# A change to a kernel

A Trainium2 kernel in raw Bass. Each change is traced through the code before it is run; then its result is given, and at the end why.

## The inputs

From the reference program:

~~~python
D_MODEL = 1024
BATCH = 1
SEQ = 256
DEPTH = 1
N_META = 16
CHUNK = 128
Q_BLOCK = 128
PAD = CHUNK - N_META
D_SSD = 2 * D_MODEL
SSD_HEAD_DIM = 64
H_SSD = D_SSD // SSD_HEAD_DIM
SSD_GROUPS = 4
D_STATE = 128
CONV_K = 4
CONV_DIM = D_SSD + 2 * SSD_GROUPS * D_STATE
H_ATT = 16
ATT_HEAD_DIM = 64
D_ATT = H_ATT * ATT_HEAD_DIM
N_COLS = D_SSD + CONV_DIM + H_SSD + D_ATT + 3 * D_ATT + H_ATT + 2 * D_MODEL
EPS = 1e-6
DEPTH_2 = 2
CONV_CH = 512
N_HEADS = 8
HEAD_DIM = 64
ATTN_CH = N_HEADS * HEAD_DIM
D_MIX = CONV_CH + ATTN_CH
D_IN = 2 * CONV_CH + 3 * ATTN_CH
CONV_K_2 = 31
GRID_W = 64
WIN_R = 8
WIN_C = 16
Q_CB = 16
N_CB = GRID_W // Q_CB
BAND_C = Q_CB + WIN_C
D_FF = 2816
N_EXPERTS = 8
TOP_K = 2
D_FF_EXPERT = 3584
MOE_BLK = 128
N_DENSE = (DEPTH_2 + 1) // 2
N_MOE = DEPTH_2 // 2
D_PLE = 256
LN_EPS = 1e-5
DEEPNORM_ALPHA = (2.0 * DEPTH_2) ** 0.25
DEEPNORM_BETA = (8.0 * DEPTH_2) ** -0.25
_drawn_inputs = setup_inputs
def setup_inputs(seed=0):
    out = dict(first_inputs(seed))
    for name, value in second_inputs(seed + 1).items():
        if name != "x":
            out[name + "_2"] = value
    return out
def setup_inputs(seed=0):
    import zlib
    import numpy as np
    out = dict(_drawn_inputs(seed))
    spreads = {}
    factors = {'b_in_2': 5.729,
     'conv_b_2': 5.953,
     'conv_ln_g_2': 7.331,
     'conv_ln_b_2': 14.11,
     'rpb_2': 64.0,
     'ple_gate_b_2': 25.535,
     'b_out_2': 3.403}
    for name, (base, spread) in spreads.items():
        noise = np.random.default_rng([zlib.crc32(name.encode()), seed]).standard_normal(out[name].shape)
        drawn = base * np.exp(spread * noise) if base else spread * noise
        out[name] = __import__('jax').numpy.asarray(drawn.astype(out[name].dtype))
    for name, factor in factors.items():
        out[name] = (out[name] * factor).astype(out[name].dtype)
    return out
~~~

## The kernel

This version passes the check below. Parts that the changes do not touch are left out, as marked.

~~~python
from contextlib import ExitStack
import numpy as np
import concourse.bass as bass
from concourse import mybir
ALU = mybir.AluOpType
ACT = mybir.ActivationFunctionType
AX = mybir.AxisListType
F32 = mybir.dt.float32
I32 = mybir.dt.int32
F32R = mybir.dt.float32r
P = 128
D = 1024
KT = D // P
SEQ, META = 256, 16
# ... lines 15 to 20 left out
H_ATT = 16
# ... lines 22 to 24 left out
D_FF, D_FFE, N_EXP, D_PLE = 2816, 3584, 8, 256
FF_TILES = D_FF // P
FF_STEPS = FF_TILES // 2
E_STEPS = D_FFE // 512
# ... lines 29 to 32 left out
HALF, QUARTER = P // 2, P // 4
HEAVY_RANKS, SMALL_RANKS, MAX_TRIPS = (1, 2, 0), (4, 3, 5, 6), 6
N_SMALL = len(SMALL_RANKS)
TILED = tuple(2 if rank == 3 else 4 for rank in SMALL_RANKS)
MID_STEPS, HEAVY_STEPS, SMALL_STEPS = 2 * E_STEPS, 3 * E_STEPS, N_SMALL * E_STEPS
LATE_RING, LATE_HI, LOOK = 9, 4, 3
TRIP = LATE_RING * -(-E_CHUNKS // LATE_RING)
ROW_64, ROW_3, ROW_QUARTERS, SPARE_ROW = 3 * P, 3 * P + HALF, 4 * P, 4 * P + 3 * QUARTER
# ... lines 41 to 48 stand in the diff
XBC_CHUNKS, Z_FIRST, GATE_FIRST, WPS_FIRST = 12, 12, 20, 24
L1_FIRST, L1_SPLIT = 32, 20
WPA_FIRST, WO_FIRST = 52, 56
XBC_HI_SLOTS, L1_HI_SLOTS = 3, 2
# ... lines 53 to 59 stand in the diff
LAYER_CHUNKS, CONV_AT, MIX_AT, GATE_AT = 21, 10, 13, 17
SHIFTS, TAP_STEPS = 4, 8
STACK_W = SEQ + 4 * (TAP_STEPS - 1)
UP_W = 288
FF_ORDER = [c for s in range(FF_STEPS) for c in [("w1", s), ("w3", s)] + ([("w2", s - 1)] if s else [])]
# ... lines 65 to 67 left out
LAYER_FIRST = (L1_CHUNKS, L1_CHUNKS + LAYER_CHUNKS + 3 * FF_STEPS)
FF_FIRST = L1_CHUNKS + LAYER_CHUNKS
FIRST_SLOT = N_DENSE % RING
# ... lines 71 to 77 stand in the diff
V_TAP, TAPS = V_RT + KT * N_EXP, 32
V_SM = V_TAP + 2 * TAPS
V_ALL = V_SM + KT * 48
# ... lines 81 to 98 left out
def _merged_order():
    small = []
# ... lines 101 to 105 left out
    heavy = []
# ... lines 107 to 113 left out
    order, small, ahead = [], iter(small), 0
# ... lines 115 to 129 left out
ORDER = _merged_order()
AT = {part: m for m, part in enumerate(ORDER)}
STATIC = len(ORDER)
TURN_AT = [AT["small", t, 3] + 1 for t in range(SMALL_STEPS)]
HEAVY_TURN_AT = [AT["heavy", u + 1, 0] if u < MID_STEPS else AT["heavy", u, 3] + 2 for u in range(HEAVY_STEPS)]
GATHERS = ((ROW_QUARTERS, P), (0, P), (ROW_64, P), (2 * P, P))
# ... lines 136 to 139 left out
def _hi_slots():
    used, slots = [-1, -2, -3, -3], {}
    for m in HEAVY:
# ... lines 143 to 145 left out
        else:
            s = min((0, 2), key=lambda n: max(used[n:n + 2]))
# ... lines 148 to 160 stand in the diff
def in_expert(j, c):
    return (4 + 6 * (j - 1) + c if j else c) if c < 4 else min(4 + 6 * j + c, E_CHUNKS - 6 + c)
# ... lines 163 to 193 left out
class Count:
    def __init__(self, sem, base=0):
        self.sem, self.n, self.base = sem, 0, base
    def on(self, ins, by=1):
        ins.then_inc(self.sem, by)
        self.n += by
# ... lines 200 to 206 stand in the diff
            return ctx.enter_context(nc.semaphore(name))
        def count(name):
# ... lines 209 to 211 left out
        cst = sb("cst", [P, C_ALL])
        vec_at = -(-nc.sbuf_base // 32) * 32
        vec = sb("vec", [P, V_ALL])
        sr = sb("sr", [P, R_ALL])
        row_at = -(-nc.sbuf_base // 32) * 32
        row = sb("row", [P, 6, D])
        bvr_at = -(-nc.sbuf_base // 32) * 32
        bvr = sb("bvr", [P, 2, 512])
# ... lines 220 to 235 left out
        pair_room = sb("pair_room", [P, 2 * P])
        picked = sb("picked", [P, 2 * H_ATT], F32R)
        ncR = sb("ncR", [P, L], F32R)
        ncT = ncR[:, :].bitcast(F32)
# ... lines 240 to 249 left out
        vix = sb("vix", [P, 2])
        g12 = sb("g12", [P, 2, 2])
# ... lines 252 to 261 stand in the diff
        plan_i = sb("plan_i", [P, ID_TRIPS + 1], I32)
        arena_at = -(-nc.sbuf_base // 32) * 32
        arena = sb("arena", [P, 27840])
        def at(off, *shape):
            n = int(np.prod(shape))
            v = arena[:, off:off + n]
            if len(shape) == 2:
                return v.rearrange("p (a b) -> p a b", a=shape[0])
            return v
# ... lines 271 to 290 left out
        cc, rdiag = at(9792, 4, SEQ), at(24064, 2, P)
        k2, q2, v2 = at(10816, 4, SEQ), at(11840, N_HEADS, SEQ), at(26624, 2, 512)
        sc2, p2T, o2 = at(13888, 3, SEQ), at(14656, 2, SEQ), at(15168, 2, 512)
        tb = at(16384, N_HEADS, 6 * GRID_W)
# ... lines 295 to 302 stand in the diff
        quarters_x, halves_x = at(1024, KT, P), at(0, KT, P)
        loop_x, squared = at(2560, KT, HALF), at(8448, 2, D)
        hT_small = [bvr[:, n, 0:SEQ] for n in range(2)]
        hT_64 = at(20736, 2, P)
# ... lines 307 to 352 left out
        ident = cst[:, C_ID:C_ID + P]
# ... lines 354 to 358 left out
        iota = cst[:, C_IOTA:C_IOTA + P]
# ... lines 360 to 368 left out
        ps = [ctx.enter_context(nc.psum_tensor(f"bank{b}", [P, 512], F32)) for b in range(8)]
        def many(ap, n, axis=-1):
            axis = axis % (len(ap.shape) + 1)
            a = ap.unsqueeze(axis)
            shape = list(a.shape)
            shape[axis] = n
            return a.to_broadcast(shape)
        TILE_COLS = [slice(META, META + P), slice(META + P, L), slice(0, META)]
# ... lines 377 to 384 stand in the diff
            sem("tb_in"), sem("pT_in"), sem("ident_stk_in"), sem("values_in"), sem("stored"))
        act, dve = count("act_step"), count("dve_step")
        S = {n: count(n) for n in (
# ... lines 388 to 394 left out
            "ln_done hT_ps hT_done p_ps p_act p_dve dw_ps conv_ready vv_ps vv_done cn_done cq_done cv_ps "
# ... lines 396 to 402 stand in the diff
            if isinstance(value, int):
                assert value >= 0
                if value == 0:
                    return
            eng.wait_ge(S[name].sem, value + S[name].base)
# ... lines 408 to 425 left out
        def late_count(m):
            k, first = m // LATE_RING, PLACE_ORDER[m % LATE_RING]
# ... lines 428 to 449 left out
        def _(sp):
            sp.dma_start(h[:, 0, :], x[0:P, :]).then_inc(ld_x, 16)
            sp.dma_start(h[:, 1, :], x[P:2 * P, :]).then_inc(x_in, 16)
            sp.dma_start(ring[:, 0, :], w_dense[0]).then_inc(ready[0], 16)
            sp.wait_ge(ld_vec, 16)
            sp.wait_ge(ld_cst, 16)
# ... lines 456 to 471 left out
            wait(sp, "router_done", 1)
# ... lines 473 to 490 left out
            wait(sp, "router_done", 2)
            trips = sp.value_load(plan_i[0:1, ID_TRIPS:ID_TRIPS + 1], min_val=1, max_val=MAX_TRIPS)
            with sp.Fori(0, trips) as t:
                e = sp.value_load(plan_i[0:1, bass.ds(t, 1)], min_val=0, max_val=N_EXP - 1)
                for c in range(E_CHUNKS):
                    sp.wait_ge(chunks_used.sem, t * TRIP + (N_DENSE + STATIC - LATE_RING + c + 1))
# ... lines 497 to 505 left out
        def _(pool):
            def load_row(name, index, turn=0):
                s = ROWS_OF[name]
                pool.dma_start(row[:, s, :], rows[index:index + 1, :].to_broadcast([P, D])).then_inc(row_in[s], 16)
# ... lines 510 to 517 left out
            pool.dma_start(bvr[:, :, :], bv.to_broadcast([P, 2, 512])).then_inc(values_in, 16)
# ... lines 519 to 548 left out
            pool.wait_ge(chunks_used.sem, L1_FIRST)
# ... lines 550 to 558 stand in the diff
                pool.dma_start(vm_spread[16 * e:16 * e + META, :, HD * e:HD * e + HD],
# ... lines 560 to 569 left out
            def residual(i):
                pool.wait_ge(row_in[ROWS_OF["b_out"]], 16 * (i + 2) - 16)
                for j in range(2):
                    S["ple_done"].on(pool.tensor_scalar(pre[j], h[:, j, :], ALPHA, None, ALU.mult))
                    pool.wait_ge(S["ple_done"].sem, S["ple_done"].n)
                    S["ple_done"].on(pool.tensor_tensor(pre[j], pre[j], row[:, ROWS_OF["b_out"], :], ALU.add))
            def embed(i):
                for j in range(2):
                    wait(pool, "ple_act", 8 * i + 4 + 2 * j + 2)
                    if i:
                        pool.wait_ge(chunks_used.sem, N_DENSE + EMBED_AT[3 * j])
                    S["ple_done"].on(pool.tensor_tensor(fe[:, j, :], fe[:, j, :], ppx[:, j, :], ALU.mult))
                    if i:
                        pool.wait_ge(chunks_used.sem, N_DENSE + EMBED_AT[3 * j + 1])
                    pool.wait_ge(S["ple_done"].sem, S["ple_done"].n)
                    S["ple_done"].on(pool.tensor_scalar(ppx[:, j, :], h[:, j, :], ALPHA, None, ALU.mult))
                    if i:
                        pool.wait_ge(chunks_used.sem, N_DENSE + EMBED_AT[3 * j + 2])
                    pool.wait_ge(S["ple_done"].sem, S["ple_done"].n)
                    S["ple_done"].on(pool.tensor_tensor(fe[:, j, :], fe[:, j, :], ppx[:, j, :], ALU.add))
            for i in range(2):
# ... lines 591 to 601 left out
                pool.dma_start(tb, tbias[i]).then_inc(tb_in, 16)
# ... lines 603 to 617 left out
                embed(i)
# ... lines 619 to 654 stand in the diff
        def _(pe):
# ... lines 656 to 682 left out
            def split_l1(k):
                c = taken[0]
                if c:
                    wait(pe, "w_lo", c + 2)
                return split_chunk(c, l1_hi(c), k)
            def split_features(n_tiles, bank, cols, free, done, after=None):
                for f in range(n_tiles):
# ... lines 690 to 692 left out
                    t, cs = slice((f % 2) * P, (f % 2 + 1) * P), slice(*cols)
                    if taken[0] == 1:
                        wait(pe, "w_hi", f + 1)
# ... lines 696 to 699 left out
                        wait(pe, "w_lo", f + 1)
                        for k in range(KT):
                            ins = mm(out_, wr[:, k, t], uTh[:, k, cs], start=False, stop=k == KT - 1,
                                     skip_group_check=True)
# ... lines 704 to 753 left out
            for n, t in enumerate((0, 2, 1)):
                wait(pe, "hn_ready", n + 1)
                for k in range(KT):
                    rows = hn[:, t, k * P:(k + 1) * P] if t < 2 else hnm[0:META, k * P:(k + 1) * P]
# ... lines 758 to 781 left out
            def cumulate():
# ... lines 783 to 788 left out
                pe.matmul(ps[6][0:META, 64:96], triu[0:META, 0:META], ad[2], start=True, stop=True,
                          skip_group_check=True)
                pe.matmul(ps[6][:, 96:128], ones[0:META, :], ad[2], start=True, stop=True, skip_group_check=True)
                pe.matmul(ps[6][:, 128:160], ones, ad[0], start=True, stop=True, skip_group_check=True)
                for j in range(2):
                    pe.matmul(ps[7][0:H_SSD, P * j:P * j + P], ad[j], triu, start=True, stop=True,
                              skip_group_check=True)
# ... lines 796 to 1068 left out
            def layer(i):
# ... lines 1070 to 1256 left out
                wait(pe, "places", 1)
# ... lines 1258 to 1267 left out
            for m, (kind, s) in enumerate(FF_ORDER):
                assert taken[0] == FF_FIRST + m
                wait(pe, "w_lo", FF_RESTS + m + 1)
# ... lines 1271 to 1294 left out
                else:
                    bank, free, done = (0, "f_sl", "f1_ps") if kind == "w1" else (2, "f_hid", "f3_ps")
# ... lines 1297 to 1307 left out
            def late_split(m, k):
                wait(pe, "w_lo", MOE_RESTS + HEAVY_NO[m] + 1)
# ... lines 1310 to 1313 left out
            def half_columns(n, width):
                return slice(n * width, (n + 1) * width)
            def tiled_product(n_tiles, out_, x, w, start, stop):
                rows_, width = P // n_tiles, w.shape[1] // n_tiles
                for n in range(n_tiles):
                    ins = mm(out_[rows_ * n:rows_ * n + rows_, :], x, w[:, half_columns(n, width)], start=start, stop=stop,
                             skip_group_check=True)
                return ins
            def gather_list(width):
                for k in range(KT):
                    bank, at_ = (6 + k // 4, k % 4 * P) if width == P else (6, k * HALF)
# ... lines 1325 to 1348 left out
            def static_small(m, t, c):
# ... lines 1350 to 1355 left out
                        wait(pe, "p_xa", EVICTED[l])
                elif c == 4:
# ... lines 1358 to 1363 stand in the diff
                else:
                    small_second(TILED[l], hT_small[t % 2], late_whole(m, 2), j, c - 4)
            def heavy_first(m, u, c):
                d = u - MID_STEPS
                if c == 0:
                    wait(pe, "b_sl", u)
                    if u % E_STEPS == 0 and d < 0:
                        wait(pe, "m_xgv", 2 * (u // E_STEPS) + 2)
                    if d == 0:
# ... lines 1373 to 1378 stand in the diff
                    wait(pe, "b_lo", u)
                x = (xgT, xgR) if d < 0 else big_x
# ... lines 1381 to 1392 left out
            def heavy_second(m, u, half):
                (e, j), d = divmod(u, E_STEPS), u - MID_STEPS
                if half == 0:
                    wait(pe, "b_lo", u + 1)
# ... lines 1397 to 1402 stand in the diff
                    for c in range(2):
                        cs = half_columns(c, 512)
                        ins = split_product(ps[2 + c][:, :], (hidE[:, 2 * half + k, :], hidR[:, 2 * half + k, :]),
                                            (wh[:, k, cs], wr[:, k, cs]), first and k == 0, last and k == 1)
# ... lines 1407 to 1414 left out
            def turn_heavy(u):
                wait(pe, "b_hid", u + 1)
                for b in range(4):
                    ins = pe.transpose(ps[1][:, b * P:(b + 1) * P], hid[:, b * P:(b + 1) * P], ident)
                S["b_tr"].on(ins)
                if u >= MID_STEPS:
                    wait(pe, "b_hid64", u - MID_STEPS + 1)
# ... lines 1422 to 1427 stand in the diff
                elif c < 4:
                    heavy_first(m, step, c)
                else:
                    heavy_second(m, step, c - 4)
# ... lines 1432 to 1435 left out
                if m in GATHER_AT:
                    g = GATHER_AT.index(m)
                    wait(pe, "x_sel", g + 1)
# ... lines 1439 to 1444 left out
                    else:
                        wait(pe, "places", 3)
                    gather_list(GATHERS[g][1])
# ... lines 1448 to 1456 stand in the diff
            wait(pe, "b_hT64", E_STEPS)
# ... lines 1458 to 1463 stand in the diff
                        wait(pe, "s_hT", step)
                        if j == 0:
                            wait(pe, "p_xa", t + (EVICTED[1] + 1))
                    elif c == 4:
                        wait(pe, "s_hT", step + 1)
                        if j == 0:
                            wait(pe, "s_y", t + (N_SMALL + 1))
# ... lines 1471 to 1476 left out
                    if (j, c) == (0, 3):
# ... lines 1478 to 1489 stand in the diff
            def fin(ins):
                act.on(ins)
                a.wait_ge(act.sem, act.n)
            a.dma_start(hm[0:META, :], meta).then_inc(ld_meta, 16)
            a.dma_start(ident, consts[:, C_ID:C_ID + P]).then_inc(ident_stk_in, 16)
            a.dma_start(vec[:, :], vecs).then_inc(ld_vec, 16)
            a.dma_start(cst[:, C_TO:C_ALL], consts[:, C_TO:C_ALL]).then_inc(ld_cst, 16)
            a.dma_start(sr[:, :], srow.to_broadcast([P, R_ALL])).then_inc(ld_small, 16)
            a.wait_ge(dve.sem, 1)
            a.activation(sp2[:, 0, 0:1], neg_half[:, :], ACT.Square)
            for n, t in enumerate((2, 0, 1)):
                a.wait_ge((ld_x, x_in, ld_meta)[t], 16)
# ... lines 1502 to 1506 left out
            a.wait_ge(ld_vec, 16)
# ... lines 1508 to 1513 left out
            def round_l1(c):
                first, slots = (0, XBC_HI_SLOTS) if c < Z_FIRST else (Z_FIRST, L1_HI_SLOTS)
# ... lines 1516 to 1527 left out
            a.wait_ge(ld_small, 16)
# ... lines 1529 to 1888 left out
            wait(a, "m_g", 1)
# ... lines 1890 to 1896 left out
            wait(a, "m_xgv", 2)
            def finished(kind, step, c):
                a.wait_ge(chunks_used.sem, N_DENSE + AT[kind, step, c] + 1)
# ... lines 1900 to 1921 left out
            def copy_list(g):
                wait(a, "p_g", g + 1)
                name, x = (("p_xa", quarters_x), ("b_xa", big_x[0]), ("p_xa", halves_x))[g]
                for n in range(2):
                    S[name].on(a.activation(x[:, 4 * n:4 * n + 4, :], ps[6 + n][:, :].rearrange("p (k n) -> p k n", k=4),
# ... lines 1927 to 1934 stand in the diff
                    if m == AT["small", t, 3] + 1:
                        finished("small", t, 3)
                        silu_small(t, TILED[t // E_STEPS])
# ... lines 1938 to 1965 left out
            wait(a, "router_done", 2)
            trips = a.value_load(plan_i[0:1, ID_TRIPS:ID_TRIPS + 1], min_val=1, max_val=MAX_TRIPS)
            with a.Fori(0, trips) as t:
                wait(a, "p_g", t + (len(GATHERS) + 1))
                S["p_xa"].on(a.activation(loop_x, ps[6][:, :].rearrange("p (k n) -> p k n", k=KT), ACT.Copy))
                for j in range(E_STEPS):
                    step = t * E_STEPS + (SMALL_STEPS + j)
                    a.wait_ge(chunks_used.sem, t * TRIP + (N_DENSE + STATIC + LOOP_AT[j, 3] + 1))
# ... lines 1974 to 1980 stand in the diff
                S["squares"].on(a.activation(squared[:, j, :], fe[:, j, :], ACT.Square, bias=nmax[:, j:j + 1],
                                             accum_out=ss[:, j:j + 1]))
        @block.vector
        def _(v):
            def fin(ins):
                dve.on(ins)
                v.wait_ge(dve.sem, dve.n)
# ... lines 1988 to 2006 left out
            v.wait_ge(ld_vec, 16)
            def rest_dense(c, hi, n_rounded):
                wait(v, "w_hi", n_rounded)
                s = c % RING
                S["w_lo"].on(v.tensor_tensor(wrest[:, s, :], ring[:, s, :], hi.bitcast(F32), ALU.subtract))
# ... lines 2012 to 2018 stand in the diff
            S["small_split"].on(v.tensor_tensor(wsm_lo[:, :, :], vec[:, V_SM:V_SM + KT * 48].rearrange("p (k n) -> p k n", k=KT),
                                                wsm_hi[:, :, :].bitcast(F32), ALU.subtract))
# ... lines 2021 to 2024 left out
            for f in range(2):
                wait(v, "w_hi", f + 1)
                S["w_lo"].on(v.tensor_tensor(feature(wrest[:, 0, :], f), feature(ring[:, 0, :], f),
                                             feature(l1_hi(0), f).bitcast(F32), ALU.subtract))
            v.wait_ge(ld_small, 16)
# ... lines 2030 to 2098 left out
                S["m_ready"].on(v.tensor_tensor(d3, d3, many(ps[2][:, j * P:(j + 1) * P], GH, 1), ALU.mult))
# ... lines 2100 to 2267 left out
                S["w_lo"].on(v.tensor_tensor(pTR[:, :, :], pTs[:, :, :], pTH[:, :, :].bitcast(F32), ALU.subtract))
# ... lines 2269 to 2490 left out
                    S["w_lo"].on(v.tensor_tensor(wrest[:, last, x], ring[:, last, x], hi[:, x], ALU.subtract))
# ... lines 2492 to 2528 left out
                S["w_lo"].on(v.tensor_tensor(late_rest(n), late_raw(n), late_hi(n).bitcast(F32), ALU.subtract))
# ... lines 2530 to 2552 left out
            S["router_done"].on(v.tensor_copy(plan_i[:, ID_RANK:ID_TRIPS], id_of[:, 0:N_EXP - 1]))
# ... lines 2554 to 2556 left out
            def last_norm(g, b):
# ... lines 2558 to 2565 left out
                    S["sums_in"].on(v.tensor_scalar(nmax[:, t:t + 1], rs[:, 2 * t:2 * t + 1], -1.0 / D, None, ALU.mult))
                def spread(t):
                    wait(v, "squares", t + 1)
# ... lines 2569 to 2583 left out
            def rest_gathered(i, bank):
                for b in range(2):
                    x = slice(4 * b, 4 * b + 4)
                    wait(v, "m_xga", 2 * i + b + 1)
                    S["m_xgv"].on(v.tensor_tensor(xgR[:, x, :],
                                                  ps[bank + b][:, :].rearrange("p (k n) -> p k n", k=4), xgT[:, x, :].bitcast(F32),
                                                  ALU.subtract))
# ... lines 2591 to 2635 left out
            def choose(g):
                first, width = GATHERS[g]
                if g:
                    wait(v, "p_g", g)
                else:
                    wait(v, "m_g", 1)
# ... lines 2642 to 2649 left out
            def list_loop():
# ... lines 2651 to 2662 left out
                S["router_done"].on(v.tensor_copy(plan_i[:, ID_TRIPS:ID_TRIPS + 1], n_over[:, :]))
            choose(0)
            def combination():
                wait(v, "r_e", 1)
# ... lines 2667 to 2686 stand in the diff
                wait(v, "s_sl", t + 1)
                wait(v, "s_tr", t)
# ... lines 2689 to 2699 left out
            def rest_hid(u):
                wait(v, "b_hi", u + 1)
                S["b_lo"].on(v.tensor_tensor(hidR[:, :, :], ps[1][:, :].rearrange("p (k n) -> p k n", k=4),
# ... lines 2703 to 2710 stand in the diff
                for c in range(2):
                    S["b_y"].on(v.tensor_copy(y_big[:, 512 * c:512 * c + 512], ps[2 + c][:, :]))
                wait(v, "ple_done", 20)
                S["b_whole"].on(v.tensor_copy(y_64, ps[7][:, :]))
            for m in range(STATIC + 1):
# ... lines 2716 to 2718 left out
                for u in range(HEAVY_STEPS):
                    if m == AT["heavy", u, 3] + 1:
                        gate_heavy(u)
                        if u >= MID_STEPS:
                            gate_64(u - MID_STEPS)
                    if m == HEAVY_TURN_AT[u] + 1:
                        rest_hid(u)
# ... lines 2726 to 2733 stand in the diff
                        wait(v, "b_xa", n + 1)
# ... lines 2735 to 2745 left out
                if b in HEAVY_NO and b >= AHEAD:
                    wait(v, "w_hi", MOE_ROUNDED + HEAVY_NO[b] + 1)
                    S["w_lo"].on(v.tensor_tensor(late_rest(b), late_raw(b), late_hi(b).bitcast(F32), ALU.subtract))
# ... lines 2749 to 2753 left out
                if m == CHOSEN_AT:
# ... lines 2755 to 2791 stand in the diff
    n = w.shape[1] // 256
# ... lines 2793 to 2814 left out
def _constants():
# ... lines 2816 to 2821 left out
    c[:, C_NEG:C_NEG + P] = np.where(t[None, :] > t[:, None], NEG, 0.0)
# ... lines 2823 to 2828 stand in the diff
    return c
def _bias_layout(rpb):
# ... lines 2831 to 2835 left out
    parts = []
# ... lines 2837 to 2842 left out
def _lay_out(i):
# ... lines 2844 to 2859 left out
    for n in range(2):
# ... lines 2861 to 2865 left out
        if n == 0:
            w1, w3, w2 = _features(f("ffn_w1_2")[0]), _features(f("ffn_w3_2")[0]), _rows(f("ffn_w2_2")[0])
            parts = {"w1": w1, "w3": w3, "w2": w2}
# ... lines 2869 to 2884 left out
    small = np.concatenate([dt, fr], axis=1)
# ... lines 2886 to 2890 left out
    rows = [f("gate_bias")[0, :D], f("gate_bias")[0, D:], f("norm_post")[0], f("ln_in_g_2"), f("ln_in_b_2")]
# ... lines 2892 to 2915 left out
~~~

## The check

Each version is built for the chip and then run in the instruction-level simulator with its race detector on. The run must end, and the outputs must be finite and agree with the reference within bounds. A version can fail by a data race, a semaphore race, a deadlock, NaN or inf, wrong values, a read of memory that it has not written, or a refusal by the build. The simulator fills memory that was never written with NaN and refuses most reads of bytes that still belong to an earlier tile. The race detector takes semaphore waits and drains, with what follows from them, as order. Queue order serves between TensorE's matmuls and transposes, except in the row-tile case below; on another engine it does not order a compute instruction's write after an earlier compute instruction's read, whatever the distance. It also counts as data races, when nothing orders them, two engines on one PSUM bank and 32-partition quadrant, reads included; two matmuls from different row tiles of one tiling mode into one bank and quadrant; and two Pool instructions in which different Q7 cores both read or both write the same 16 partitions, the cores being counted from each operand's start partition. A wait on an engine's compute instruction covers its earlier compute instructions. Most reads of SBUF or PSUM bytes last written under another tensor's name are refused, padding included.

## Change 1, to the kernel above

~~~diff
--- before.py
+++ after.py
@@ -41,8 +41,6 @@
 EXTRA_ROW = SPARE_ROW + HALF
 FIRST_ROW = tuple(ROW_3 if rank == 3 else ROW_QUARTERS + QUARTER * (rank - 4) for rank in SMALL_RANKS)
 ID_LOOP, ID_RANK, ID_TRIPS = 0, MAX_TRIPS, MAX_TRIPS + N_EXP - 1
-Y_ROWS = EXTRA_ROW + (MAX_TRIPS - 1) * HALF
-ZEROED = 16 * ((Y_ROWS - SPARE_ROW) // P)
 HI_SLOTS = 6
 FF_HI_SLOTS = 3
 FF_EARLY, FF_LO_EARLY = 3, 2
@@ -53,7 +51,7 @@
 L1_SPLITS = 61
 START_FILL = 12
 AHEAD = 4
-EMBED_AT = (78, 86, 94, 102, 110, 117)
+EMBED_AT = (66, 74, 82, 90, 98, 105)
 LISTED_AT, CHOSEN_AT, PLACES_AT = 24, 30, 36
 FIRST_LOAD, HEAVY_LOAD, BIG_LOAD, SMALL_LOAD, PACE = 36, 30, 49, {2: 20, 4: 12}, 24
 PROJ_CHUNKS, MIX_CHUNKS, GATE_CHUNKS, ROW_CHUNKS = 11, 4, 4, 4
@@ -71,7 +69,8 @@
 PLACE_ORDER = (0, 1, 6, 7, 2, 3, 4, 5, 8)
 C_ID, C_TO, C_ST, C_NEG, C_IOTA, C_WIN, C_TOM = 0, 128, 384, 512, 640, 768, 832
 C_PAIR = C_TOM + L
-C_ALL = C_PAIR + 2 * H_ATT
+C_ROW = C_PAIR + 2 * H_ATT
+C_ALL = C_ROW + 3
 V_PRE, V_CW, V_CB, V_SN, V_L = 0, 8, 104, 128, 144
 VL_BG, VL_BA, VL_BK, VL_BQ, VL_CB, VL_G, VL_B, VL_N = 0, 4, 8, 12, 16, 20, 24, 28
 V_RT = V_L + 2 * VL_N
@@ -148,13 +147,22 @@
             slots[m], used[s:s + 2] = (s, max(used[s:s + 2]) + 1), [m, m]
     return slots
 HI_SLOT = _hi_slots()
-Y_DONE = sorted([(AT["heavy", E_STEPS * e + E_STEPS - 1, 5], "heavy", e) for e in range(3)]
-                + [(AT["small", E_STEPS * l + E_STEPS - 1, 5], "small", l) for l in range(N_SMALL)])
-Y_PARTS = [TILED[n] if kind == "small" else 3 if n == 2 else 1 for _, kind, n in Y_DONE]
-Y_STORES = sum(Y_PARTS)
-def stored_by(kind, n):
-    k = [part[1:] for part in Y_DONE].index((kind, n))
-    return ZEROED + 16 * sum(Y_PARTS[:k + 1])
+def _last(kind, n):
+    return AT[kind, E_STEPS * n + E_STEPS - 1, 5]
+BIG_DONE = _last("heavy", 2)
+COMBINED = (("heavy", 0, EMBED_AT[-1] + 4, (EMBED_AT[-1] + 5, EMBED_AT[-1] + 9)),
+            ("small", 0, _last("small", 0) - 2, (_last("small", 0) + 2, _last("small", 0) + 4)),
+            ("heavy", 1, _last("heavy", 1) - 2, (_last("heavy", 1) + 4, _last("heavy", 1) + 8)),
+            ("small", 1, _last("small", 1) - 4, tuple(_last("small", 1) + 1 + r for r in range(4))),
+            ("small", 2, _last("small", 2) - 4, tuple(_last("small", 2) + 1 + r for r in range(4))))
+ROUNDS = [(m, kind, n, r, len(at)) for kind, n, _, at in COMBINED for r, m in enumerate(at)]
+assert [part[0] for part in ROUNDS] == sorted(part[0] for part in ROUNDS)
+assert _last("heavy", 0) < ROUNDS[0][0] and ROUNDS[3][0] + 1 < AT["heavy", MID_STEPS, 0]
+assert ROUNDS[5][0] < AT["heavy", MID_STEPS, 4] and ROUNDS[9][0] < AT["small", 2 * E_STEPS, 4]
+assert ROUNDS[13][0] < AT["small", 3 * E_STEPS, 4] and BIG_DONE + 3 < STATIC
+N_ROUNDS, N_PICKED = len(ROUNDS), len(COMBINED)
+def rounds_of(kind, n):
+    return 1 + max(k for k, part in enumerate(ROUNDS) if part[1:3] == (kind, n))
 LOOP_ORDER = [part for j in range(E_STEPS) for part in [(j, c) for c in range(4)] + ([(j - 1, 4), (j - 1, 5)] if j else [])]
 LOOP_ORDER += [(E_STEPS - 1, 4), (E_STEPS - 1, 5)]
 LOOP_AT = {part: n for n, part in enumerate(LOOP_ORDER)}
@@ -200,7 +208,6 @@
         return ins
 def build(nc, x, meta, consts, vecs, srow, rows, bv, tbias, pT, w_dense, w_moe, out):
     with ExitStack() as ctx:
-        y_rows = nc.dram_tensor("y_rows", (Y_ROWS, D), F32).ap()
         def sb(name, shape, dt=F32):
             return ctx.enter_context(nc.sbuf_tensor(name, shape, dt))
         def sem(name):
@@ -252,10 +259,7 @@
         asg = sb("asg", [P, 2, N_EXP])
         posm = sb("posm", [P, 2, N_EXP])
         dest = sb("dest", [P, 4])
-        from_i = sb("from_i", [P, 4], I32)
-        in_last = sb("in_last", [P, 4])
-        limit = sb("limit", [P, 2])
-        weight = sb("weight", [P, 4])
+        row_id = sb("row_id", [P, N_PICKED + 4])
         first_pos = sb("first_pos", [P, 2, 2])
         in_list = sb("in_list", [P, 4])
         n_over = sb("n_over", [P, 1])
@@ -295,8 +299,9 @@
         pTs, fe, ppx = at(19456, 2, SEQ), at(22016, 2, D), at(24576, 2, D)
         slf, hidf = at(8192, 2, SEQ), at(8704, 2, SEQ)
         sle, hid, ysb = at(5120, 512), at(5632, 512), at(6656, D)
-        sel, selg, selT = at(7680, 2, P), at(7936, 2, P), at(8192, 2, P)
-        yg = (at(0, D), at(1024, D), at(24576, D), at(4096, D))
+        sel, selT, second_T = at(7680, 2, P), (at(7936, SEQ), at(8192, SEQ)), at(24576, SEQ)
+        all_dest = (bvr[:, 0, SEQ:2 * SEQ], bvr[:, 1, SEQ:2 * SEQ])
+        all_gate = (pair_room[:, 0:SEQ], vec[:, V_SM:V_SM + SEQ])
         sl_small, hid_small = at(21760, SEQ), at(20992, SEQ)
         sl_64, hid_64 = at(21248, SEQ), at(21504, SEQ)
         y_big, y_small, y_64 = at(3072, D), at(2048, 512), at(26112, 512)
@@ -377,8 +382,8 @@
         TILE_ROWS = [P, P, META]
         ready = [sem(f"ready{s}") for s in range(RING)]
         chunks_used = count("chunks_used")
-        ld_x, ld_meta, ld_cst, ld_vec, ld_small, x_in, moe_dma = (sem(n) for n in (
-            "ld_x", "ld_meta", "ld_cst", "ld_vec", "ld_small", "x_in", "moe_dma"))
+        ld_x, ld_meta, ld_cst, ld_vec, ld_small, x_in = (sem(n) for n in (
+            "ld_x", "ld_meta", "ld_cst", "ld_vec", "ld_small", "x_in"))
         row_in = [sem(f"row_in{s}") for s in range(6)]
         rows_used = count("rows_used")
         tb_in, pT_in, ident_stk_in, values_in, stored = (
@@ -396,7 +401,7 @@
             "cat_done cat_lo s_ps s_in s_exp t_ps t_done a_ps a_ready aT_ps aT_done mix_ps mix_done "
             "pg_ps pg_in ple_act pp_ps ple_done f1_ps f3_ps f_sl f_hid f_out "
             "pow_in pow_done rl_ps r_top r_e place_ps router_done "
-            "sums_in squares w_hi w_lo places m_g m_xga m_xgv m_ya m_yv m_cb m_fe y_kept x_sel x_run"
+            "sums_in squares w_hi w_lo places m_g m_xga m_xgv m_ya m_yv m_cb c_half c_sel c_ps c_add f_sel x_sel x_run"
         ).split()}
         S.update({n: Count(S[old].sem, total) for n, (old, total) in SECOND_USE.items()})
         def wait(eng, name, value):
@@ -550,9 +555,6 @@
             for n, name in enumerate(("norm_post", "ln_in_g", "ln_in_b")):
                 load_row(name, 2 + n)
             load_row("ln2_b", 5 + 5)
-            for n in range(SPARE_ROW, Y_ROWS, P):
-                pool.dma_start(y_rows[n:n + P, :].rearrange("(p a) (c n) -> p (a c) n", p=64, n=SEQ),
-                               many(ncT[64:128, 0:SEQ], 8, 1)).then_inc(moe_dma, 16)
             wait(pool, "v_done", 6)
             by_head = "p (n e c) -> p n e c"
             for e in range(8):
@@ -619,36 +621,6 @@
                 if i == 0:
                     for j in range(2):
                         power(rstd[:, j:j + 1], 1)
-            def keep_tiled(first, y, n):
-                for c in range(n):
-                    cs, rs_ = slice(D // n * c, D // n * (c + 1)), slice(P // n * c, P // n * (c + 1))
-                    pool.dma_start(y_rows[bass.ds(first, P // n), cs], y[rs_, 0:D // n]).then_inc(moe_dma, 16)
-            for _, kind, n in Y_DONE:
-                if kind == "small":
-                    wait(pool, "s_y", n + 1)
-                    keep_tiled(FIRST_ROW[n], y_small, TILED[n])
-                elif n < 2:
-                    wait(pool, "m_ya", n + 1)
-                    wait(pool, "m_yv", n + 1)
-                    pool.dma_start(y_rows[(n + 1) * P:(n + 2) * P, :], ysb).then_inc(moe_dma, 16)
-                else:
-                    wait(pool, "b_y", 2)
-                    pool.dma_start(y_rows[0:P, :], y_big).then_inc(moe_dma, 16)
-                    wait(pool, "b_whole", 1)
-                    keep_tiled(ROW_64, y_64, 2)
-                pool.wait_ge(moe_dma, stored_by(kind, n))
-            wait(pool, "places", 2)
-            wait(pool, "router_done", 2)
-            trips = pool.value_load(plan_i[0:1, ID_TRIPS:ID_TRIPS + 1], min_val=1, max_val=MAX_TRIPS)
-            with pool.Fori(0, trips) as t:
-                wait(pool, "s_y", t + (N_SMALL + 1))
-                keep_tiled(t * HALF + SPARE_ROW, y_small, 2)
-                pool.wait_ge(moe_dma, t * 32 + (ZEROED + 16 * (Y_STORES + 2)))
-                S["y_kept"].on(pool.nop())
-                for n in range(4):
-                    pool.indirect_dma_start(yg[n], None, y_rows, bass.IndirectOffsetOnAxis(from_i[:, n:n + 1], 0)) \
-                        .then_inc(tb_in, 16)
-                pool.wait_ge(tb_in, t * 64 + (32 + 64))
             for j in range(2):
                 power(rstd[:, j:j + 1], 1)
         @block.tensor
@@ -1358,6 +1330,8 @@
                     wait(pe, "s_hT", t + 1)
                     if j == 0:
                         wait(pe, "s_y", l)
+                        if l > 1:
+                            wait(pe, "c_add", rounds_of("small", l - 1))
                 wait_late(pe, m)
                 if c < 4:
                     small_first(TILED[l], lambda kk: small_x(l, kk), late_whole(m, 4), c)
@@ -1373,6 +1347,7 @@
                         wait(pe, "b_xa", 2)
                         wait(pe, "b_xv", 2)
                         wait(pe, "places", 3)
+                        wait(pe, "c_add", rounds_of("small", 0))
                     elif d > 0:
                         wait(pe, "b_hT64", d)
                 elif c == 2:
@@ -1397,6 +1372,8 @@
                     if j == 0:
                         wait(pe, "m_ya", e)
                         wait(pe, "m_yv", e)
+                        if e == 2:
+                            wait(pe, "c_add", rounds_of("heavy", 1))
                 wh, wr = late_split(m, 2)
                 first, last = j == 0 and half == 0, j == E_STEPS - 1 and half == 1
                 for k in range(2):
@@ -1422,6 +1399,60 @@
                     for b in range(2):
                         ins = pe.transpose(ps[6][:, b * P:(b + 1) * P], hid_64[:, b * P:(b + 1) * P], ident)
                     S["b_tr64"].on(ins)
+            def combine(bank, n_tiles, picks, y, t, c, start, stop):
+                tokens = slice(t * P, (t + 1) * P)
+                if n_tiles == 1:
+                    return pe.matmul(bank[:, :], picks[:, tokens], y[:, half_columns(c, 512)], start=start, stop=stop,
+                                     skip_group_check=True)
+                rows_ = half_columns(c, HALF)
+                return pe.matmul(bank[:, :], picks[rows_, tokens], y[rows_, :], start=start, stop=stop, skip_group_check=True)
+            def combine_quarters(banks, picks, parts, start):
+                for n in range(2):
+                    for bank, (t, c) in zip(banks, parts):
+                        rows_ = half_columns(2 * c + n, QUARTER)
+                        ins = pe.matmul(bank[:, half_columns(n, SEQ)], picks[rows_, t * P:(t + 1) * P], y_small[rows_, 0:SEQ],
+                                        start=start, stop=True, skip_group_check=True)
+                    if n == 0:
+                        S["c_half"].on(ins)
+                        pe.wait_ge(S["c_half"].sem, S["c_half"].n)
+                return ins
+            def combine_round(k):
+                _, kind, n, r, rounds = ROUNDS[k]
+                number = [part[0:2] for part in COMBINED].index((kind, n))
+                wait(pe, "c_sel", number + 1)
+                wait(pe, "c_add", k if r or k == 2 else 0)
+                if kind == "heavy":
+                    wait(pe, "m_ya", n + 1)
+                    wait(pe, "m_yv", n + 1)
+                else:
+                    wait(pe, "s_y", n + 1)
+                picks, first = selT[number % 2], 2 if n else 6
+                if kind == "heavy":
+                    for c in range(2):
+                        ins = combine(ps[first + c], 1, picks, ysb, r, c, True, True)
+                elif rounds == 2:
+                    ins = combine_quarters((ps[6], ps[7]), picks, ((r, 0), (r, 1)), True)
+                elif TILED[n] == 2:
+                    ins = combine(ps[5], 2, picks, y_small, r // 2, r % 2, True, True)
+                else:
+                    ins = combine_quarters((ps[5],), picks, (divmod(r, 2),), True)
+                S["c_ps"].on(ins)
+            def combine_big():
+                wait(pe, "b_y", 2)
+                wait(pe, "c_sel", N_PICKED + 1)
+                for q in range(4):
+                    ins = combine(ps[q], 1, selT[N_PICKED % 2], y_big, q // 2, q % 2, True, False)
+                S["c_ps"].on(ins)
+            def combine_64():
+                wait(pe, "b_whole", 1)
+                wait(pe, "c_sel", N_PICKED + 2)
+                for q in range(4):
+                    combine(ps[q], 2, selT[(N_PICKED + 1) % 2], y_64, q // 2, q % 2, False, False)
+            def combine_last():
+                wait(pe, "s_y", N_SMALL)
+                wait(pe, "c_sel", N_PICKED + 3)
+                ins = combine_quarters(ps[0:4], selT[N_PICKED % 2], [divmod(q, 2) for q in range(4)], False)
+                S["c_ps"].on(ins)
             for m, (kind, step, c) in enumerate(ORDER):
                 if kind == "small":
                     static_small(m, step, c)
@@ -1448,9 +1479,19 @@
                 if m == PLACES_AT:
                     wait(pe, "places", 2)
                     wait(pe, "p_xa", EVICTED[1])
-                    for t in range(2):
-                        ins = pe.transpose(ps[6][:, t * P:(t + 1) * P], selg[:, t, :], ident)
+                    for b, columns in enumerate((dest[:, :], g12[:, :, :].rearrange("p t j -> p (t j)"))):
+                        for n in range(4):
+                            ins = pe.matmul(ps[6 + b][:, n * P:(n + 1) * P], columns[:, n:n + 1].to_broadcast([P, P]), ident,
+                                            start=True, stop=True, skip_group_check=True)
                     S["place_ps"].on(ins)
+                for k, part in enumerate(ROUNDS):
+                    if m == part[0]:
+                        combine_round(k)
+                if m == BIG_DONE + 2:
+                    combine_big()
+                if m == BIG_DONE + 3:
+                    combine_64()
+            combine_last()
             assert over[0] == 0
             wait(pe, "router_done", 2)
             trips = pe.value_load(plan_i[0:1, ID_TRIPS:ID_TRIPS + 1], min_val=1, max_val=MAX_TRIPS)
@@ -1458,6 +1499,12 @@
             with pe.Fori(0, trips) as t:
                 wait(pe, "x_sel", t + (len(GATHERS) + 1))
                 gather_list(HALF)
+                wait(pe, "s_y", t + (N_SMALL + 1))
+                wait(pe, "c_sel", t + (N_PICKED + 4))
+                wait(pe, "c_add", t + (N_ROUNDS + 1))
+                for q in range(4):
+                    ins = combine(ps[q], 2, selT[0], y_small, q // 2, q % 2, True, True)
+                S["c_ps"].on(ins)
                 for n, (j, c) in enumerate(LOOP_ORDER):
                     step = t * E_STEPS + (SMALL_STEPS + j)
                     if c == 0:
@@ -1478,12 +1525,10 @@
                         turn_small(step, 2)
                     elif c == 4 and j + 1 < E_STEPS:
                         turn_small(step + 1, 2)
-            wait(pe, "b_y", 2)
             wait(pe, "s_ya", 1)
+            wait(pe, "f_sel", 1)
             for q in range(4):
-                t, c = divmod(q, 2)
-                rows_ = slice(HALF * c, HALF * c + HALF)
-                S["m_cb"].on(pe.matmul(ps[q][:, :], selT[rows_, t, :], y_small[rows_, :], start=True, stop=True))
+                S["m_cb"].on(combine(ps[q], 2, selT[0], y_small, q // 2, q % 2, True, True))
             assert taken[0] == N_DENSE
         @block.scalar
         def _(a):
@@ -1927,8 +1972,7 @@
                                             ACT.Copy))
             def keep_mid(e):
                 finished("heavy", E_STEPS * e + E_STEPS - 1, 5)
-                if e:
-                    a.wait_ge(moe_dma, stored_by("heavy", 0))
+                wait(a, "c_ps", rounds_of("heavy", 0) if e else 0)
                 S["m_ya"].on(a.activation(ysb[:, 0:512], ps[2][:, :], ACT.Copy))
             for m in range(STATIC + 1):
                 for t in range(SMALL_STEPS):
@@ -1974,7 +2018,7 @@
                     silu_small(step, 2)
                     copy_small(step, 2, hT_small[j % 2])
             a.wait_ge(chunks_used.sem, trips * TRIP + (N_DENSE + STATIC))
-            a.wait_ge(moe_dma, trips * 32 + (ZEROED + 16 * Y_STORES))
+            a.wait_ge(S["c_ps"].sem, trips + (N_ROUNDS + 2))
             S["s_ya"].on(a.activation(y_small, ps[5][:, :], ACT.Copy))
             for j in range(2):
                 a.wait_ge(S["sums_in"].sem, j + 1)
@@ -2012,7 +2056,7 @@
             def rest_l1(c):
                 rest_dense(c, l1_hi(c), c + 2)
             v.wait_ge(ld_cst, 16)
-            v.tensor_copy(picked[:, :], cst[:, C_PAIR:C_ALL])
+            v.tensor_copy(picked[:, :], cst[:, C_PAIR:C_ROW])
             S["mask_ready"].on(v.tensor_copy(future_r[:, :], neg_future))
             S["mask_ready"].on(v.tensor_copy(ident_r[:, :], ident))
             wait(v, "small_split", 1)
@@ -2667,20 +2711,34 @@
                 fin(v.tensor_scalar(g12[:, 0, :], g12[:, 1, :], 1.0, None, ALU.add))
                 fin(v.reciprocal(g12[:, 0, :], g12[:, 0, :]))
                 fin(v.tensor_tensor(g12[:, 1, :], g12[:, 1, :], g12[:, 0, :], ALU.mult))
-                v.tensor_scalar(limit[:, 0:1], n_over[:, :], float(HALF), float(EXTRA_ROW - HALF), ALU.mult, ALU.add)
-                fin(v.tensor_scalar(limit[:, 1:2], n_over[:, :], float(HALF), float(EXTRA_ROW - HALF - 1), ALU.mult, ALU.add))
-                v.tensor_scalar(from_i[:, :], dest[:, :], limit[:, 1:2], None, ALU.min)
-                fin(v.tensor_scalar(weight[:, :], dest[:, :], limit[:, 0:1], None, ALU.is_lt))
-                v.tensor_tensor(weight[:, :], weight[:, :], g12[:, :, :].rearrange("p t j -> p (t j)"), ALU.mult)
-                fin(v.tensor_scalar(in_last[:, :], dest[:, :], limit[:, 0:1], None, ALU.subtract))
-                io64 = many(iota[:, 0:HALF], 2, 1)
-                for j in range(2):
-                    v.tensor_scalar(selg[:, j, :].rearrange("p (a n) -> p a n", a=2), io64, in_last[:, j:j + 1],
-                                    g12[:, 0, j:j + 1], ALU.is_equal, ALU.mult)
-                    ins = v.tensor_scalar(selT[:, j, :].rearrange("p (a n) -> p a n", a=2), io64, in_last[:, 2 + j:3 + j],
-                                          g12[:, 1, j:j + 1], ALU.is_equal, ALU.mult)
-                fin(ins)
-                S["places"].on(v.tensor_tensor(selg[:, :, :], selg[:, :, :], selT[:, :, :], ALU.add))
+                firsts = [(0, (n + 1) * P) if kind == "heavy" else (TILED[n] // 2, FIRST_ROW[n]) for kind, n, _, _ in COMBINED]
+                firsts += [(0, 0), (1, ROW_64), (TILED[-1] // 2, FIRST_ROW[-1]), (1, EXTRA_ROW - 2 * HALF)]
+                for n, (kind, first) in enumerate(firsts):
+                    ins = v.tensor_scalar(row_id[:, n:n + 1], cst[:, C_ROW + kind:C_ROW + kind + 1], float(first), None, ALU.add)
+                S["places"].on(ins)
+            def pick(n, id_at, step):
+                step(v.scalar_tensor_tensor(second_T, all_dest[1], row_id[:, id_at:id_at + 1], all_gate[1],
+                                            ALU.is_equal, ALU.mult))
+                step(v.scalar_tensor_tensor(selT[n], all_dest[0], row_id[:, id_at:id_at + 1], all_gate[0],
+                                            ALU.is_equal, ALU.mult))
+                return v.tensor_tensor(selT[n], selT[n], second_T, ALU.add)
+            def pick_static(number):
+                v.wait_ge(S["c_sel"].sem, number) if number else wait(v, "ple_done", 20)
+                S["c_sel"].on(pick(number % 2, number, fin))
+            def add_rows(bank, t, c):
+                cs = slice(512 * c, 512 * c + 512)
+                return v.tensor_tensor(fe[:, t, cs], fe[:, t, cs], bank[:, :], ALU.add)
+            def add_round(k):
+                _, kind, n, r, rounds = ROUNDS[k]
+                wait(v, "c_ps", k + 1)
+                wait(v, "c_add", k)
+                if rounds == 2:
+                    first = 2 if (kind, n) == ("heavy", 1) else 6
+                    for c in range(2):
+                        ins = add_rows(ps[first + c], r, c)
+                else:
+                    ins = add_rows(ps[5], r // 2, r % 2)
+                S["c_add"].on(ins)
             def finished(kind, step, c):
                 v.wait_ge(chunks_used.sem, N_DENSE + AT[kind, step, c] + 1)
             def gate_small(t, n):
@@ -2703,8 +2761,6 @@
                                              hidE[:, :, :].bitcast(F32), ALU.subtract))
             def keep_mid(e):
                 finished("heavy", E_STEPS * e + E_STEPS - 1, 5)
-                if e:
-                    v.wait_ge(moe_dma, stored_by("heavy", 0))
                 S["m_yv"].on(v.tensor_copy(ysb[:, 512:1024], ps[3][:, :]))
             def keep_big():
                 finished("heavy", HEAVY_STEPS - 1, 5)
@@ -2726,8 +2782,6 @@
                 for l in range(N_SMALL):
                     if m == AT["small", E_STEPS * l + E_STEPS - 1, 5] + 1:
                         finished("small", E_STEPS * l + E_STEPS - 1, 5)
-                        if l:
-                            v.wait_ge(moe_dma, stored_by("small", l - 1))
                         S["s_y"].on(v.tensor_copy(y_small[:, 0:D // TILED[l]], ps[5][:, 0:D // TILED[l]]))
                 if m == GATHER_AT[1] + 1:
                     for n in range(2):
@@ -2755,37 +2809,65 @@
                     combination()
                 if m == PLACES_AT + 1:
                     wait(v, "place_ps", 2)
-                    S["places"].on(v.tensor_copy(selT[:, :, :], ps[6][:, 0:2 * P].rearrange("p (j n) -> p j n", j=2)))
+                    for t in range(2):
+                        v.tensor_copy(all_dest[t], ps[6][:, t * SEQ:(t + 1) * SEQ])
+                        ins = v.tensor_copy(all_gate[t], ps[7][:, t * SEQ:(t + 1) * SEQ])
+                    S["places"].on(ins)
                 if m == GATHER_AT[-1] + 1:
                     wait(v, "x_sel", len(GATHERS))
                     fin(v.tensor_scalar(in_list[:, :], dest[:, :], -float(EXTRA_ROW - HALF), None, ALU.add))
+                for number, part in enumerate(COMBINED):
+                    if m == part[2]:
+                        if number == 0:
+                            v.wait_ge(S["places"].sem, 3)
+                        pick_static(number)
+                for k, part in enumerate(ROUNDS):
+                    if m == part[0] + 1:
+                        add_round(k)
+                if m == BIG_DONE - 1:
+                    pick_static(N_PICKED)
+                    pick_static(N_PICKED + 1)
+                if m == BIG_DONE + 4:
+                    wait(v, "c_ps", N_ROUNDS + 1)
+                    pick_static(N_PICKED + 2)
+            wait(v, "c_ps", N_ROUNDS + 2)
+            wait(v, "c_add", N_ROUNDS)
+            for q in range(4):
+                ins = add_rows(ps[q], q // 2, q % 2)
+            S["c_add"].on(ins)
+            loop_row = row_id[:, N_PICKED + 3:N_PICKED + 4]
             v.wait_ge(S["router_done"].sem, 2)
             trips = v.value_load(plan_i[0:1, ID_TRIPS:ID_TRIPS + 1], min_val=1, max_val=MAX_TRIPS)
             with v.Fori(0, trips) as t:
                 S["x_run"].on(v.tensor_scalar(in_list[:, :], in_list[:, :], -float(HALF), None, ALU.add))
+                S["x_run"].on(v.tensor_scalar(loop_row, loop_row, float(HALF), None, ALU.add))
                 wait(v, "p_g", t + len(GATHERS))
-                wait(v, "x_run", t * 2 + 1)
+                wait(v, "x_run", t * 5 + 2)
                 for j in range(2):
                     ins = v.tensor_scalar(sel[:, j, 0:HALF], iota[:, 0:HALF], in_list[:, j:j + 1], None, ALU.is_equal)
                 S["x_run"].on(ins)
-                wait(v, "x_run", t * 2 + 2)
+                wait(v, "x_run", t * 5 + 3)
                 for j in range(2):
                     ins = v.scalar_tensor_tensor(sel[:, j, 0:HALF], iota[:, 0:HALF], in_list[:, 2 + j:3 + j],
                                                  sel[:, j, 0:HALF], ALU.is_equal, ALU.add)
                 S["x_sel"].on(ins)
                 v.wait_ge(chunks_used.sem, t * TRIP + (N_DENSE + STATIC))
-                v.wait_ge(moe_dma, t * 32 + (ZEROED + 16 * Y_STORES))
                 S["s_y"].on(v.tensor_copy(y_small, ps[5][:, :]))
+                wait(v, "c_sel", t + (N_PICKED + 3))
+                S["x_run"].on(v.scalar_tensor_tensor(second_T, all_dest[1], loop_row, all_gate[1], ALU.is_equal, ALU.mult))
+                S["x_run"].on(v.scalar_tensor_tensor(selT[0], all_dest[0], loop_row, all_gate[0], ALU.is_equal, ALU.mult))
+                wait(v, "x_run", t * 5 + 5)
+                S["c_sel"].on(v.tensor_tensor(selT[0], selT[0], second_T, ALU.add))
+                wait(v, "c_ps", t + (N_ROUNDS + 3))
+                wait(v, "c_add", t + (N_ROUNDS + 1))
+                for q in range(4):
+                    ins = add_rows(ps[q], q // 2, q % 2)
+                S["c_add"].on(ins)
                 for j in range(E_STEPS):
                     gate_small(t * E_STEPS + (SMALL_STEPS + j), 2)
-            wait(v, "ple_done", 20)
-            v.wait_ge(tb_in, trips * 64 + 32)
-            for q in range(4):
-                if q >= 2:
-                    v.wait_ge(S["m_fe"].sem, q - 1)
-                S["m_fe"].on(v.scalar_tensor_tensor(fe[:, q % 2, :], yg[q], weight[:, q:q + 1], fe[:, q % 2, :],
-                                                    ALU.mult, ALU.add))
-            v.wait_ge(S["m_fe"].sem, 4)
+            v.wait_ge(S["c_add"].sem, trips + (N_ROUNDS + 1))
+            fin(v.tensor_scalar(loop_row, loop_row, float(HALF), None, ALU.add))
+            S["f_sel"].on(pick(0, N_PICKED + 3, fin))
             last_norm(row_of("ln2_g", 3), row_of("ln2_b", 2))
         assert all(S[old].n == total for old, total in SECOND_USE.values())
 def _features(w):
@@ -2823,6 +2905,8 @@
     c[:, C_IOTA:C_IOTA + P] = t[None, :]
     c[:META, C_TOM:C_TOM + META] = t[:META, None] <= t[None, :META]
     c[:META, C_TOM + META:C_PAIR] = 1.0
+    for n, rows in enumerate((P, HALF, QUARTER)):
+        c[:, C_ROW + n] = t % rows
     for m in range(H_ATT):
         c[[2 * m, 32 + 2 * m, 65 + 2 * m, 97 + 2 * m], C_PAIR + m] = 1.0
         c[[m, 32 + m], C_PAIR + H_ATT + m] = 1.0
~~~

### Trace

1. Hunks in order.
- `Y_ROWS`, `ZEROED`, `y_rows`, `moe_dma`, the Pool zero-fill, stores and indirect gathers are removed.
- `EMBED_AT` moves 12 chunks earlier; `C_ROW` adds 3 constant columns (`t % 128`, `% 64`, `% 32`).
- `COMBINED`, `ROUNDS`, `rounds_of`: 2+2+2+4+4 = 14 rounds, `N_PICKED` = 5.
- New buffers: `row_id` [P, 9]; `selT` a pair at 7936 and 8192; `second_T` at 24576; `all_dest` in `bvr`; `all_gate` in `pair_room` and `vec`.
- New counts `c_half c_sel c_ps c_add f_sel`; `m_fe` and `y_kept` go.
- PE: `c_add` waits, `combine*` into banks 0 to 7, broadcast matmuls at `PLACES_AT`, a combine in the loop.
- ACT: `keep_mid` and the last copy wait on `c_ps`.
- DVE: `pick`, `add_round`, copies of banks 6 and 7, loop additions; three `moe_dma` waits vanish.

2. Round table. `TILED` = (4, 2, 4, 4). Rounds 0,1 are heavy 0 (banks 6,7); 2,3 small 0 (6,7); 4,5 heavy 1 (2,3); 6 to 9 small 1 (bank 5); 10 to 13 small 2 (bank 5). So `rounds_of` gives heavy 0 = 2, small 0 = 4, heavy 1 = 6, small 1 = 10, small 2 = 14. `c_ps` reaches 14 after the rounds, 15 after `combine_big`, 16 after `combine_last`, and 17+t in trip t. ACT's final `trips + (N_ROUNDS + 2)` and DVE's `t + (N_ROUNDS + 3)` agree with these.

3. Semaphore count. Six counts... corrected: five are added, three names removed (`m_fe`, `y_kept`, `moe_dma`), a net growth of two. The total is set in lines left out.

4. Shapes and constants. `firsts` has 5 + 4 = 9 entries, matching `row_id`. Small 0 uses kind `4 // 2` = 2 (`t % 32`), small 1 kind 1 (`t % 64`). The loop row starts at `EXTRA_ROW - 2 * HALF` = `SPARE_ROW - HALF`; after the first add it is `SPARE_ROW`, the rows the old `keep_tiled(t * HALF + SPARE_ROW, ...)` stored. After the loop it is `SPARE_ROW + trips * HALF`, the old `limit[:, 0]` if trips equals `n_over`. Values line up. `vec[:, V_SM:V_SM + 256]` lies inside the 384 columns of the small weights.

5. `PLACES_AT` matmuls. Bank 6 receives four 128-column blocks, each with `start=True`; nothing accumulates, so clearing bits harms no data. Each output row holds `dest[:, n]` along the free axis. `dest` columns are (choice, tile) as the old `in_last[:, 2 + j]` shows, and `g12` flattened as `(t j)` has the same order, so `all_dest[t]` and `all_gate[t]` pair up. Bank 7 is new here. The wait `p_xa, EVICTED[1]` covers ACT's `copy_list`, which reads both 6 and 7. Later gathers wait `places, 3`. The stationary operand with step 0 is something the Trainium skill does not rule on.

6. Row tiles. `combine_quarters` round 2 writes bank 6 from rows 0:32 and bank 7 from rows 64:96, waits `c_half`, then rows 32:64 and 96:128. The two row tiles on one bank are separated by that wait. Round 3 begins after `c_add` ≥ 3. In `combine_last`, banks 0 to 3 take rows 0:32, 64:96, 0:32, 64:96, one tile per bank, then the same wait. `combine_64` uses 64-row tiles, a different tiling mode from the 32-row ones after it.

7. Accumulation bits. `combine_big` starts banks 0 to 3 at `BIG_DONE + 2`; `combine_64` and `combine_last` add. A `turn_heavy` into bank 1 after that point would clear the bits, but all heavy steps end at `BIG_DONE`. Which banks `small_first` and `turn_small` use is left out.

8. `selT` reuse by DVE. Pick number k+2 overwrites `selT[k % 2]`, which PE read in the rounds of pick k. Pick 2 sits at `_last("heavy", 1) - 2`; pick 0's rounds 0,1 were added by DVE after `c_ps` ≥ 2, provided those adds precede it, which the sorted rounds suggest. Pick 5 (`selT[1]`, at `BIG_DONE - 1`) follows pick 3's rounds 6 to 9; pick 6 (`selT[0]`) follows pick 4's rounds 10 to 13, which needs round 13 to be before `BIG_DONE - 1`. The asserts do not state that, and `ORDER` is built in lines left out. Pick 7 waits `c_ps` ≥ 15.

9. Same-engine hazards in `pick`. `second_T` is rewritten after the previous add read it; `v.wait_ge(S["c_sel"].sem, number)` closes that. In the loop, `wait(v, "c_sel", t + 8)` does the same: eight static picks, then one per trip. After the loop, `c_add` ≥ trips+15 covers the earlier add. `x_run` gives 5 increments per trip, thresholds 2, 3, 5 for t = 0 and 7, 8, 10 for t = 1. The `loop_row` add of trip t+1 follows reads covered by `x_run` ≥ 5t+5. `second_T` overlays `ppx`; pick 0 waits `ple_done` 20.

10. `y_small` in the static part. The removed wait guarded the copy for l against readers of l−1. For l = 2, 3 PE waits `c_add` 10, 14 before the chunk that DVE's `finished` waits on. For l = 1 it is enough that DVE has itself passed `add_round(3)` (`c_ps` ≥ 4). The assert `ROUNDS[3][0] + 1 < AT["heavy", MID_STEPS, 0]` and a gap of seven small steps make this likely. `ysb[:, 512:1024]` for e = 1 comes after `add_round(1)` by the sort order: round 1 < round 2 < round 4 − 4 only if spaced so; round 3 precedes the first big step and small 0 ends early, so this holds on any plausible order.

11. `y_small` and `selT[0]` in the loop, trip 0. `combine_last` reads both; DVE waited `c_ps` ≥ 16 before the loop. Trip t: DVE waited `c_ps` ≥ t+17 in that trip before trip t+1 rewrites them. In trip 0 DVE copies `ps[5]`, still small 3's result, and rows `SPARE_ROW`.. match no token, so zeros are added, as in the old scheme. PE waits `s_y` ≥ t+5 and `c_add` ≥ t+15 before banks 0 to 3 are rewritten. Does the loop's own `small_first` use banks 0 to 3 while DVE adds? Those lines are left out.

12. The tail. PE's final matmuls wait `s_ya` and `f_sel`; `f_sel` follows DVE's last `add_rows`, so banks 0 to 3 are free. The dropped `b_y` wait is held in `combine_big`. `fe` is complete at `c_add` ≥ trips+15 before `last_norm`.

13. Banks 6, 7 and 2, 3. Round 0 waits no `c_add`; it writes 6,7 after pick 0, which follows DVE's place copies. ACT readers of 6,7 from gathers depend on positions left out. Round 4 writes 2,3 after `m_ya`, `m_yv` ≥ 2, and heavy 2 waits `c_add` ≥ 6. Round 4 also waits `c_sel` ≥ 3, which follows DVE's adds of banks 6,7. Round 6 writes bank 5 after `s_y` ≥ 2. `combine_big` writes banks 0,1 after `b_y`, which DVE issues after `finished`; ACT's reads of those banks precede chunks already waited on.

14. Weighing. No printed line gives a certain fault. The riskiest new access is PE rewriting banks 0 to 3 in the loop, closed by `wait(pe, "c_add", t + (N_ROUNDS + 1))`. Open risks sit in unseen order positions and would show as a data race. The forecast is a pass, narrowly.

Verdict before the run: it passes the check (chance of passing: 52 in 100).

### Result

The version passed the check. It also gave the right result on a Trainium2 chip.

## Why change 1 passed

A near version failed with a data race:

~~~text
PsumBankConflict: PSUM bank conflict (core 0): PE WRITE(bank6) and the earlier PE WRITE(bank6) both use PSUM bank 6, partitions 0-31, and nothing orders them: the earlier instruction is PE instruction #7232 and engine PE is only synchronized with PE instructions through #7215. PSUM collision: two Tensor Engine matmuls from different row tiles (stationary operands at SBUF partitions 0 and 32, tiling mode 32x128) write the same PSUM bank quadrant (partitions 0-127 and 0-127) without ordering. The PE array runs different row tiles of one tiling mode concurrently; on trn2 this is NRT error 1004 (PSUM_COLLISION) at 4 or more fp32 columns per matmul and silently wrong sums at 1-2 columns.
[cut]
~~~

From that version to this one:

~~~diff
--- before.py
+++ after.py
@@ -402,5 +402,5 @@
             "pg_ps pg_in ple_act pp_ps ple_done f1_ps f3_ps f_sl f_hid f_out "
             "pow_in pow_done rl_ps r_top r_e place_ps router_done "
-            "sums_in squares w_hi w_lo places m_g m_xga m_xgv m_ya m_yv m_cb c_sel c_ps c_add f_sel x_sel x_run"
+            "sums_in squares w_hi w_lo places m_g m_xga m_xgv m_ya m_yv m_cb c_half c_sel c_ps c_add f_sel x_sel x_run"
         ).split()}
         S.update({n: Count(S[old].sem, total) for n, (old, total) in SECOND_USE.items()})
@@ -1405,12 +1405,15 @@
                     return pe.matmul(bank[:, :], picks[:, tokens], y[:, half_columns(c, 512)], start=start, stop=stop,
                                      skip_group_check=True)
-                if n_tiles == 2:
-                    rows_ = half_columns(c, HALF)
-                    return pe.matmul(bank[:, :], picks[rows_, tokens], y[rows_, :], start=start, stop=stop,
-                                     skip_group_check=True)
+                rows_ = half_columns(c, HALF)
+                return pe.matmul(bank[:, :], picks[rows_, tokens], y[rows_, :], start=start, stop=stop, skip_group_check=True)
+            def combine_quarters(banks, picks, parts, start):
                 for n in range(2):
-                    rows_ = half_columns(2 * c + n, QUARTER)
-                    ins = pe.matmul(bank[:, half_columns(n, SEQ)], picks[rows_, tokens], y[rows_, 0:SEQ], start=start,
-                                    stop=stop, skip_group_check=True)
+                    for bank, (t, c) in zip(banks, parts):
+                        rows_ = half_columns(2 * c + n, QUARTER)
+                        ins = pe.matmul(bank[:, half_columns(n, SEQ)], picks[rows_, t * P:(t + 1) * P], y_small[rows_, 0:SEQ],
+                                        start=start, stop=True, skip_group_check=True)
+                    if n == 0:
+                        S["c_half"].on(ins)
+                        pe.wait_ge(S["c_half"].sem, S["c_half"].n)
                 return ins
             def combine_round(k):
@@ -1424,11 +1427,14 @@
                 else:
                     wait(pe, "s_y", n + 1)
-                n_tiles, y = (1, ysb) if kind == "heavy" else (TILED[n], y_small)
-                if rounds == 2:
-                    first = 2 if (kind, n) == ("heavy", 1) else 6
+                picks, first = selT[number % 2], 2 if n else 6
+                if kind == "heavy":
                     for c in range(2):
-                        ins = combine(ps[first + c], n_tiles, selT[number % 2], y, r, c, True, True)
+                        ins = combine(ps[first + c], 1, picks, ysb, r, c, True, True)
+                elif rounds == 2:
+                    ins = combine_quarters((ps[6], ps[7]), picks, ((r, 0), (r, 1)), True)
+                elif TILED[n] == 2:
+                    ins = combine(ps[5], 2, picks, y_small, r // 2, r % 2, True, True)
                 else:
-                    ins = combine(ps[5], n_tiles, selT[number % 2], y, r // 2, r % 2, True, True)
+                    ins = combine_quarters((ps[5],), picks, (divmod(r, 2),), True)
                 S["c_ps"].on(ins)
             def combine_big():
@@ -1446,6 +1452,5 @@
                 wait(pe, "s_y", N_SMALL)
                 wait(pe, "c_sel", N_PICKED + 3)
-                for q in range(4):
-                    ins = combine(ps[q], TILED[-1], selT[N_PICKED % 2], y_small, q // 2, q % 2, False, True)
+                ins = combine_quarters(ps[0:4], selT[N_PICKED % 2], [divmod(q, 2) for q in range(4)], False)
                 S["c_ps"].on(ins)
             for m, (kind, step, c) in enumerate(ORDER):
~~~

The most fragile place is the combine for lists tiled four ways. `picks[rows_, ...]` is a 32-row stationary operand, and two such row tiles write one bank: columns `half_columns(n, SEQ)`, all 128 partitions. The deciding rule is in the message and in the Trainium skill's page "PSUM — Partial Sum Buffer": different row tiles of one tiling mode may not write one bank and quadrant without ordering, and PE queue order does not give it.

In the near version `for n in range(2)` issued both tiles back to back. The message names bank 6 and stationary operands at partitions 0 and 32. That fits round 2 (small 0, `first` = 6, c = 0): rows 0:32, then 32:64, both into `ps[6]`.

Here `combine_quarters` puts `n` outermost, so each pass gives a bank one row tile. Between the passes stand `S["c_half"].on(ins)` and `pe.wait_ge(S["c_half"].sem, S["c_half"].n)`. The increment sits on the last matmul of pass 0 and, by the check's rule, covers the earlier ones. Rounds 10 to 13 and `combine_last` use the same function. Rounds 3 and 11 to 13, which reuse a bank, wait on `c_add` first.

These matmuls are 256 columns wide, so the message predicts error 1004 on trn2 for the near version (no chip run of it is shown). This version was right on a chip.

The trace in hindsight. The forecast was right. Step 6 decided it, closing the row-tile conflict with the `c_half` wait; step 14 ranked the loop's banks as riskiest instead.

False steps:
- Step 1, "`combine*` into banks 0 to 7": the combines write banks 0 to 3, 5, 6 and 7, never 4.
- Step 11, "`combine_last` reads both": it reads `selT[N_PICKED % 2]` = `selT[1]`. `selT[0]` is read by `combine_64`, which `c_ps` ≥ 16 still covers as an earlier PE instruction.
- Step 12, "`fe` is complete at `c_add` ≥ trips+15": that wait closes only the `add_rows` additions; the last list is combined into banks 0 to 3 by the `m_cb` matmuls, which wait on `f_sel` and so come later.

Steps 3, 5 (`EVICTED`), 7, 8, 10, 11 and 13 rested on left-out lines or guessed `ORDER` positions. The pass settles those doubts for this run; the chip run shows the step-0 stationary operand gave right values.

To carry over. When a change adds matmuls of one tiling mode whose stationary operands start at different 32-partition rows and write one PSUM bank and quadrant, check for a completion wait or an explicit drain between the row tiles, even at disjoint columns; PE queue order does not serve there.
